# A change to a kernel

A Trainium2 kernel in Tile. Each change is traced through the code before it is run; then its result is given, and at the end why.

## The inputs

From the reference program:

~~~python
D_MODEL = 1024
BATCH = 1
SEQ = 256
DEPTH = 2
GRID_W = 64
CTX_LEN = 256
N_MIXERS = 2
N_EVEN = (DEPTH + 1) // 2
N_ODD = DEPTH // 2
CHUNK = 128
A_WIDTH = D_MODEL
A_GROUPS = 16
A_GROUP_CH = A_WIDTH // A_GROUPS
HEAD_DIM = 64
N_Q_HEADS = D_MODEL // HEAD_DIM
N_KV_HEADS = 4
Q_PER_KV = N_Q_HEADS // N_KV_HEADS
QKV_WIDTH = (N_Q_HEADS + 2 * N_KV_HEADS) * HEAD_DIM
WINDOW = 128
BLOCK = 128
ROPE_BASE = 10000.0
D_FF = (7 * D_MODEL) // 2
N_EXPERTS = 8
TOP_K = 2
EPS = 1e-6
NEG_INF = -1e30
kernel_name = 'hybrid_chunkmlp_swa_moe_dit'
_first_inputs = setup_inputs
_narrow_inputs = setup_inputs
~~~

The reference program's inputs, by name, type and shape:

~~~text
x: float32 [1, 256, 1024]
c: float32 [1, 1024]
ctx: float32 [1, 256, 1024]
c_ctx: float32 [1024]
ada_w: float32 [2, 1024, 6144]
ada_b: float32 [2, 6144]
norm_g: float32 [2, 2, 1024]
final_g: float32 [1024]
a_w_in: float32 [1, 1024, 2048]
a_v_g: float32 [1, 1024]
a_v_b: float32 [1, 1024]
a_w_s: float32 [1, 16, 128, 128]
a_b_s: float32 [1, 16, 128]
a_w_out: float32 [1, 1024, 1024]
b_w_qkv: float32 [1, 1024, 1536]
b_sink: float32 [1, 16]
b_w_out: float32 [1, 1024, 1024]
ffn_w_gate: float32 [1, 1024, 3584]
ffn_w_up: float32 [1, 1024, 3584]
ffn_w_down: float32 [1, 3584, 1024]
moe_w_router: float32 [1, 1024, 8]
moe_w_gate: float32 [1, 8, 1024, 3584]
moe_w_up: float32 [1, 8, 1024, 3584]
moe_w_down: float32 [1, 8, 3584, 1024]
~~~

## The kernel

This version passes the check below. Parts that the changes do not touch are left out, as marked.

~~~python
import numpy as np
import concourse.bass as bass
import concourse.tile as tile
from concourse import mybir
import concourse._compat as _compat
def _quiet(msg, *args, **kwargs):
    pass
_compat.warn_once_per_call_stack = _quiet
_compat.log.warn_once_per_call_stack = _quiet
F32 = mybir.dt.float32
F32R = mybir.dt.float32r
I32 = mybir.dt.int32
# ... lines 13 to 15 left out
PSUM = bass.MemoryType.PSUM
P = 128
D = 1024
DT = D // P
# ... lines 20 to 25 left out
NE = 8
# ... lines 27 to 70 left out
PARTS = {"S": (64, 1), "M": (32, 3)}
SLOTCAP = [P if m == "L" else PARTS[m][0] * PARTS[m][1] for m in MODES]
# ... lines 73 to 75 left out
def constants():
# ... lines 77 to 79 left out
    def add(name, a):
        nonlocal off
        a = np.asarray(a, np.float32).reshape(P, -1)
        CST[name] = (off, off + a.shape[1])
        off += a.shape[1]
# ... lines 85 to 92 left out
    for m, (n, k) in PARTS.items():
# ... lines 94 to 114 left out
def body(tc, nc, I, out, dbg=None):
# ... lines 116 to 118 left out
    V, A, PE = nc.vector, nc.scalar, nc.tensor
    from contextlib import ExitStack
    top = ExitStack()
    with top:
        con = top.enter_context(pool(name="con", bufs=1))
# ... lines 124 to 129 left out
        def s2t(dt=F32):
            return ph.tile([P, 512], dt, name="s2", bufs=S2)
        def wtile():
            return ph.tile([P, UNIT], F32R, name="w", bufs=4)
        def wpair():
            return [wtile() for _ in range(2)]
        def mm_ps(dt=F32):
            return psp.tile([P, 512], dt, name="mm", bufs=6)
        def tp_ps(dt=F32):
            return psp.tile([P, 512], dt, name="tp", bufs=2)
        def split(hi, lo, src):
            A.copy(hi, src)
            V.tensor_sub(lo, src, hi)
        def load_unit(src, shape):
            return fill(wst.tile([P, UNIT], F32, name="wst", bufs=3), src, shape)
        def view(t, shape):
            return t[:, :shape[0] * shape[1]].rearrange("p (a b) -> p a b", b=shape[1])
        def fill(t, src, shape):
            v = view(t, shape)
            cur["dma"] = nc.sync.dma_start(v, src).ins
            return v
        def weights(src, shape, load, pair, pieces):
            v = load(src, shape)
            hi, lo = (view(t, shape) for t in pair())
            size = shape[0] * shape[1] // pieces
            m = size // shape[1]
            for a in range(0, shape[0], max(m, 1)):
                w = min(shape[1], size)
                for b in range(0, shape[1], w):
# ... lines 159 to 172 left out
        class Stream:
# ... lines 174 to 178 left out
            def prepare(self, pair):
                src, shape, *pieces = self.units.pop(0)
                self.ready.append(weights(src, shape, self.how[0], pair, pieces[0] if pieces else self.pieces))
# ... lines 182 to 189 left out
        def by_rows(W, r0, k, c0, n):
            return W[r0:r0 + k * P, c0:c0 + n].rearrange("(k p) n -> p k n", p=P), (k, n)
# ... lines 192 to 204 left out
        cst = con.tile([P, SHORT], F32, name="cst")
        cst2 = hp.tile([P, CONST.shape[1] - SHORT], F32, name="cst2")
# ... lines 207 to 213 left out
        cc = s2t()[0:32, :P]
# ... lines 215 to 218 left out
        vec = s2t()[:, :P]
        nc.sync.dma_start(vec[0:96, :], I["ada_b"].rearrange("l (k p) -> (l k) p", p=P))
        nc.sync.dma_start(vec[96:128, :], I["norm_g"].rearrange("l n (k p) -> (l n k) p", p=P))
        sinkb = con.tile([P, NQ], F32, name="sinkb")
        fgrow = con.tile([DT, P], F32, name="fgrow")
        nsink = con.tile([P, NQ], F32, name="nsink")
        maskr = hp.tile([P, 2, P], F32R, name="maskr")
        wr = con.tile([P, DT, NE], F32, name="wr")
        def later_inputs():
            with tc.issue_after(cur["dma"]):
                nc.sync.dma_start(wr, I["moe_w_router"][0].rearrange("(k p) e -> p k e", p=P))
                nc.sync.dma_start(cst2, I["consts"][:, SHORT:])
                nc.sync.dma_start(sinkb, I["b_sink"].to_broadcast([P, NQ]))
# ... lines 232 to 240 left out
        epst = con.tile([P, 2], F32, name="epst")
# ... lines 242 to 246 left out
        A.activation(epst[:, 1:2], epst[:, 0:1], AF.Silu)
        warm = s2t()
        V.memset(warm, 0.0)
        wp = mm_ps()
# ... lines 251 to 256 left out
        cs = s2t()[0:32, :P]
# ... lines 258 to 263 left out
        def conditions():
            A.activation(cs[0:16, :], cc[0:16, :], AF.Silu)
            pt = tp_ps()
            PE.transpose(pt[:, 0:16], cs[0:16, :], ident[0:16, 0:16])
            V.tensor_copy(cT32[:, :, 0:2], pt[:, 0:16].rearrange("p (s k) -> p k s", s=2))
        def vectors():
            pt = tp_ps()
            PE.transpose(pt[:, 0:P], vec, ident)
            V.tensor_copy(vecT, pt[:, 0:P])
        def biases():
            pt = tp_ps()
            PE.transpose(pt[:, 0:32], cc, ident[0:32, 0:32])
            V.tensor_copy(bsT, pt[:, 0:32])
        def tokens_transposed(c):
            for h in range(2):
                pt = mm_ps() if h else tp_ps()
# ... lines 280 to 283 left out
                if c >= 2:
                    A.copy(dst, src)
                else:
                    cur["tt"] = V.tensor_copy(dst, src).ins
        firsts = [t[:, i * UNIT:(i + 1) * UNIT] for t in (bp.tile([P, SLOT], F32, name="b16", bufs=NB) for _ in range(2))
                  for i in range(2)][:NFIRST]
        def dense_load(src, shape):
            return fill(firsts.pop(0), src, shape) if firsts else load_unit(src, shape)
        vv = slot(F32, "p (t c) -> p t c", t=4)
        rB0 = hp.tile([P, T], F32, name="rb", bufs=1)
        r0 = con.tile([P, 3, 4], F32, name="r0")
        half = con.tile([P, 4], F32, name="half")
        V.memset(half, -0.5)
        def rpow(out_, in_):
            nc.gpsimd.tensor_tensor(out_, in_, half[:, :in_.shape[-1]], op=OP.pow)
        def squares(c):
            A.activation(vv[:, c, :], xtok[c], AF.Square, accum_out=r0[:, 0, c:c + 1])
        def first_scale(i):
            cs_ = slice(2 * i, 2 * i + 2)
            V.tensor_scalar(r0[:, 1, cs_], r0[:, 0, cs_], 1.0 / D, EPS, op0=OP.mult, op1=OP.add)
            rpow(r0[:, 2, cs_], r0[:, 1, cs_])
            dg = s2t()
# ... lines 306 to 308 left out
            pr = mm_ps()
# ... lines 310 to 317 left out
        identr = con.tile([P, P], F32R, name="identr")
        V.tensor_copy(identr, ident)
        modT = [con.tile([P, 48, 2], F32, name=f"modT{l}") for l in range(2)]
        G = [[con.tile([P, DT, 2], F32, name=f"G{l}{n}") for n in range(2)] for l in range(2)]
        g2row = con.tile([P, D], F32, name="g2row")
        def diagonals(column, m):
            dg = s2t()
# ... lines 325 to 327 left out
        def ada_first():
            sv = I["ada_w"][0].rearrange("(k p) (m d c) -> p k m d c", p=P, m=6, d=DT)
            for d in range(DT):
# ... lines 331 to 334 left out
                ps = mm_ps()
# ... lines 336 to 339 left out
                ev = s2t()
                V.tensor_copy(ev[:, :256], ps[:, :256])
                yield
                pt = tp_ps()
# ... lines 344 to 351 left out
                yield d
        def ada(l, cg):
            ps = mm_ps()
            for k in range(DT):
                u = load_unit(I["ada_w"][l, k * P:(k + 1) * P, cg * UNIT:(cg + 1) * UNIT].unsqueeze(1), (1, UNIT))
# ... lines 357 to 359 left out
                if k < DT - 1:
                    yield
            ev = s2t()
            V.tensor_copy(ev, ps)
            pt = tp_ps()
# ... lines 365 to 376 left out
            yield
        def ada_sum(l, pairs):
# ... lines 379 to 384 left out
            def finish(ps, b0):
                ev = s2t()
                V.tensor_copy(ev, ps)
                pt = tp_ps()
# ... lines 389 to 405 left out
            for pair in pairs:
                for w in range(2):
                    acc_ = [s2t() for _ in range(2)]
                    for kh in range(2):
# ... lines 410 to 417 left out
                        yield
                        n += 1
                        ready(n)
                    def sums(pair=pair, w=w, acc_=acc_):
                        if w == 0:
                            waiting[pair] = mm_ps()
# ... lines 424 to 426 left out
                    todo.append((n + ADA - 1, sums))
# ... lines 428 to 440 left out
        HS = (slice(0, 256), slice(256, 512))
        def stat(d, h):
            if d == 0:
                if h not in nst:
                    t = s2t()
                    nst.update({i: [t[:, HS[i]]] for i in range(2)})
                A.activation(nst[h][0], hT(0, h), AF.Square)
                return
            sq = s2t()[:, :256]
            A.activation(sq, hT(d, h), AF.Square)
# ... lines 451 to 454 left out
        def rtok(h):
            ps = mm_ps()
# ... lines 457 to 461 left out
            r = con.tile([P, 2, 2], F32, name="rn", bufs=2)
            V.tensor_scalar(r[:, 0, :], ps[:, 0:2], 1.0 / D, EPS, op0=OP.mult, op1=OP.add)
            rpow(r[:, 1, :], r[:, 0, :])
            return r[:, 1, :]
        def rnorm(h, r):
            dg = s2t()
            for c in range(2):
                cur["dg"] = V.tensor_scalar(dg[:, c * P:(c + 1) * P], ident, r[:, c:c + 1], None, op0=OP.mult).ins
            pr = mm_ps()
# ... lines 471 to 474 left out
        def modulated(l, n, d, h, rb):
            tmp = s2t()
            V.tensor_mul(tmp[:, :256], hT(d, h), rb)
            hn = s2t()[:, :256]
            A.activation(hn, tmp[:, :256], AF.Identity, bias=mod(l, 3 * n, d, h), scale=G[l][n][:, d, h:h + 1])
            return hn
        def hn_tiles():
            return [slot(F32R, "p (d t) -> p d t", d=DT) for _ in range(2)]
# ... lines 483 to 487 left out
        def project(hi, lo, evict, nfeed=0, look=1):
            ps = {}
            def mm(t, k):
                if k == 0:
                    ps[t] = mm_ps()
                ts = slice(t * P, (t + 1) * P)
# ... lines 494 to 502 left out
        def project_heads(hi, lo, toks, evict, after_k=None):
            u = stream.take()
            ps = {}
            def mm(t, k):
                if k == 0:
                    ps[t] = mm_ps()
                ts = slice(t * P, (t + 1) * P)
# ... lines 510 to 527 left out
        plan = [by_rows(Win, 512 * kh, 4, c0, 512) for c0 in (1024, 1536, 0, 512) for kh in range(2)]
# ... lines 529 to 534 left out
        plan += [by_rows(Wq, 0, 8, c0, 256) for c0 in (0, 256, 1024, 1280, 512, 768)]
# ... lines 536 to 547 left out
        vs_hi, vs_lo = (slot(F32R, "p (t c) -> p t c", t=4) for _ in range(2))
        ut = side_slot(F32, "p (t c) -> p t c", t=4)
        first = ada_first()
        def first_norm(d, h):
            t = s2t()
            tmp, hn = t[:, :256], t[:, 256:]
            V.tensor_mul(tmp, hT(d, h), rB0[:, HS[h]])
            A.activation(hn, tmp, AF.Identity, bias=mod(0, 0, d, h), scale=G[0][0][:, d, h:h + 1])
            split(hn_hi[:, d, HS[h]], hn_lo[:, d, HS[h]], hn)
        def first_project(evict):
# ... lines 558 to 560 left out
            def products(k, h):
                for t in (2 * h, 2 * h + 1):
                    if k == 0:
                        ps[t] = mm_ps()
                    ts = slice(t * P, (t + 1) * P)
# ... lines 566 to 578 left out
        def gelu_v(h):
            def f(t, ps):
                A.activation(vv[:, t, 512 * h:512 * h + 512], ps, AF.Gelu_apprx_tanh)
            return f
        def gelu_u(h):
            def f(t, ps):
                A.activation(ut[:, t, 512 * h:512 * h + 512], ps, AF.Gelu_apprx_tanh)
# ... lines 586 to 592 left out
        vgb, vbb = vgv[:, 0:D], vgv[:, D:2 * D]
        nc.sync.dma_start(vgb, I["a_v_g"].to_broadcast([P, D]))
        nc.sync.dma_start(vbb, I["a_v_b"].to_broadcast([P, D]))
        mv = con.tile([P, 4, 4], F32, name="bmv")
        for t in range(4):
            stt = con.tile([P, 2, 6], F32, name="bst", bufs=2)
# ... lines 599 to 612 left out
        for b in range(4):
            pt = tp_ps()
# ... lines 615 to 617 left out
        def spatial(d):
            ps = mm_ps().rearrange("p (g n c) -> p g n c", g=2, n=4)
            for g2 in range(2):
                g = 2 * d + g2
                cs_ = slice(64 * g, 64 * g + 64)
# ... lines 623 to 627 left out
        def gated(d):
            pt = tp_ps()
# ... lines 630 to 642 left out
        def out_proj(a, l, i, both, hooks, nfeed=0, each=None):
            full = slice(0, T) if both else HS[0]
            hs = (0, 1) if both else (0,)
            def mm(ps, u, d, k, sl):
                ds_ = slice((d % 2) * P, (d % 2) * P + P)
# ... lines 648 to 655 left out
            for b in range(2):
                u = stream.take(ahead_)
                feed(nfeed)
                ps = [mm_ps() for _ in range(2)]
# ... lines 660 to 662 left out
                for d2 in range(2):
                    for h in hs:
                        done(ps[d2], 2 * b + d2, h)
            u = []
            ps = [mm_ps() for _ in range(4)]
            for h in hs:
                for d in range(4, DT):
# ... lines 670 to 678 left out
                    if h == hs[-1] and d - 4 in hooks:
# ... lines 680 to 700 left out
        def ffn_down(a, hooks):
            u = []
            for run in (((0,), (1,)) if hooks else ((0, 1),)):
                sl = slice(HS[run[0]].start, HS[run[-1]].stop)
                for d in range(DT):
# ... lines 706 to 709 left out
                    with behind("dg"):
                        wh, wl = u[d // 4]
                        ps = mm_ps()
                        ds_ = slice(d % 4 * P, d % 4 * P + P)
# ... lines 714 to 724 left out
        for g in range(7):
            a = slot(F32R, "p (i f t) -> p i f t", i=2, f=4)
            sg = {}
            def gate_up_mm(ps, u, f, k, sl):
                fs = slice(f * P, f * P + P)
                mm3(ps[:, sl], u[0][:, k, fs], u[1][:, k, fs], hn_hi[:, k, sl], hn_lo[:, k, sl], k == 0, k == DT - 1)
            def evict(which, f, ps):
                if which == "g":
                    sg[f] = s2t()
                    A.activation(sg[f], ps, AF.Silu)
# ... lines 735 to 737 left out
            for which in ("g", "u"):
                if g == 0 and which == "g":
                    u = []
                    ps = []
                    for fh in range(2):
                        u.append(stream.take(TK[fh]))
                        ps += [mm_ps() for _ in range(2)]
# ... lines 745 to 758 left out
                for fh in range(2):
                    u = stream.take(2)
                    feed(FEED.get((g, which, fh), 1))
                    for f2 in range(2):
                        ps = mm_ps()
                        for k in range(DT):
                            gate_up_mm(ps, u, f2, k, slice(0, T))
# ... lines 766 to 770 left out
        vt = g2row.rearrange("p (t c) -> p t c", t=4)
# ... lines 772 to 778 left out
        def rope(ps, c, nh):
            w = nh * 64
            t1 = s2t()
            t2 = s2t()
            co = C("cos")[:, c * 64:c * 64 + 64]
            si = C("sin")[:, c * 64:c * 64 + 64]
            V.tensor_mul(t1[:, :w].rearrange("p (h e) -> p h e", e=64), ps[:, :w].rearrange("p (h e) -> p h e", e=64),
                         co.unsqueeze(1).to_broadcast([P, nh, 64]))
# ... lines 787 to 789 left out
            for b in range(2):
                for a in range(2):
                    V.tensor_mul(tv[:, :, a, b, :], pv[:, :, a, 1 - b, :],
                                 sv[:, a, b, :].unsqueeze(1).to_broadcast([P, nh, 16]))
            V.tensor_add(t1[:, :w], t1[:, :w], t2[:, :w])
            return t1[:, :w]
        def k_evict(t, ps):
            k = rope(ps, t, NKV) if t < 2 else ps[:, 0:256]
            kk = k.rearrange("p (h e) -> p h e", e=64)
            ks = [s2t(F32R).rearrange("p (h a e) -> p h a e", h=NKV, a=2) for _ in range(2)]
            A.copy(ks[0][:, :, 0, :], kk)
            A.copy(ks[0][:, :, 1, :], kk)
            for i in range(2):
                V.tensor_sub(ks[1][:, :, i, :], kk, ks[0][:, :, 0, :])
            for i in range(2):
                pt = tp_ps(F32R)
# ... lines 806 to 810 left out
                else:
                    A.copy(kT[:, i, :, t * P:(t + 1) * P], src)
        def v_evict(t, ps):
            A.copy(vt[:, t, :], ps[:, :256])
        def q_evict(kvh):
            def f(t, ps):
                q = rope(ps, t, 4).rearrange("p (h e) -> p h e", e=64)
                qs = s2t(F32R).rearrange("p (h a e) -> p h a e", h=4, a=2)
                A.copy(qs[:, :, 0, :], q)
                V.tensor_sub(qs[:, :, 1, :], q, qs[:, :, 0, :])
                pt = tp_ps(F32R)
                for h in range(4):
                    PE.transpose(pt[:, h * P:h * P + P], qs[:, h, :, :].rearrange("p a e -> p (a e)"), identr)
                A.copy(qT[kvh][:, :, t * P:(t + 1) * P], pt.bitcast(F32).rearrange("p (h t) -> p h t", h=4))
            return f
        def scores(b, g):
            kvh, qc = batches[b]
            if g == 0:
# ... lines 829 to 831 left out
                else:
                    pp[b] = [s2t() for h4 in range(4)]
            p_ = pp[b][2 * g:2 * g + 2]
            mx = con.tile([P, 6, 2], F32, name="mx", bufs=6)
            sc = {}
            for i in range(2):
                ps = mm_ps()
# ... lines 839 to 842 left out
                ks_ = slice((1 - qc) * P, (2 - qc) * P)
                PE.matmul(ps[:, ks_], identr, maskr[:, qc, :], start=False, stop=True)
                V.tensor_reduce(mx[:, 0, i:i + 1], ps, axis=AX.X, op=OP.max, negate=True)
            hs = slice(4 * kvh + 2 * g, 4 * kvh + 2 * g + 2)
            V.scalar_tensor_tensor(mx[:, 2, :], mx[:, 0, :], 0.125, nsink[:, hs], op0=OP.mult, op1=OP.min)
            V.tensor_add(mx[:, 3, :], sinkb[:, hs], mx[:, 2, :])
            for i in range(2):
                A.activation(p_[i], sc[i], AF.Exp, bias=mx[:, 2, i:i + 1], scale=0.125,
                             accum_out=mx[:, 4, i:i + 1])
            A.activation(mx[:, 3, :], mx[:, 3, :], AF.Exp)
            V.tensor_add(mx[:, 4, :], mx[:, 4, :], mx[:, 3, :])
            V.reciprocal(mx[:, 5, :], mx[:, 4, :])
            for i in range(2):
# ... lines 856 to 858 left out
                elif h4 in SCACT:
                    A.activation(p_[i], p_[i], AF.Copy, scale=mx[:, 5, i:i + 1])
                else:
                    V.tensor_scalar(p_[i], p_[i], mx[:, 5, i:i + 1], None, op0=OP.mult)
        def transposed(b, h4):
            pt = mm_ps() if h4 in TMM else tp_ps()
            for kc in range(4):
                PE.transpose(pt[:, kc * P:kc * P + P], pp[b][h4][:, kc * P:kc * P + P], ident)
            pr, par = divmod(h4, 2)
            dst = pTs[:, b % 2, :, par, pr, :]
            src = pt.rearrange("p (k q) -> p k q", k=4)
            if h4 in TACT:
                A.copy(dst, src)
            else:
                V.tensor_copy(dst, src)
        def values(b):
            kvh, qc = batches[b]
            pT = pTs[:, b % 2]
            ps = mm_ps()
# ... lines 878 to 881 left out
            qs_ = slice(qc * P, (qc + 1) * P)
            split(oT[:, 0, 2 * kvh:2 * kvh + 2, qs_], oT[:, 1, 2 * kvh:2 * kvh + 2, qs_],
# ... lines 884 to 894 left out
        def query_products(i):
# ... lines 896 to 899 left out
            ts = slice(t * P, (t + 1) * P)
            later[i] = mm_ps()
# ... lines 902 to 917 left out
        class Expert:
            def __init__(self, mode, col, arrays, e=None):
                self.mode, self.col, self.arrays, self.e = mode, col, arrays, e
                self.ya = None
            def slice(self, which, r0, k, c0, n, long=False):
                W = I["moe_w_" + which][0]
                rows_ = "(p k)" if long else "(k p)"
                if self.e is not None:
                    return W[self.e][r0:r0 + k * P, c0:c0 + n].rearrange(f"{rows_} n -> p k n", p=P)
                w = W[bass.ds(slot_expert(self.col), 1), r0:r0 + k * P, c0:c0 + n]
                if long:
                    return w.rearrange("e (p k) n -> (e p) k n", p=P)
                return w.rearrange("e (k p) n -> p (e k) n", p=P)
            def long(self, w):
                return self.mode != "M" or w == 1024
# ... lines 933 to 938 left out
        def expert_units(exs):
            last = None
            for ex in exs:
                c0 = 0
                for w in CH:
                    k = 2 * 1024 // w
                    for which in ("gate", "up"):
                        for r0 in range(0, D, k * P):
                            yield ex, (which, r0, k, c0, w), (k, w)
                    if last is not None:
                        yield from down_units(*last)
                    last = ex, c0, w
                    c0 += w
            yield from down_units(*last)
        def down_units(ex, c0, w):
            for r0 in range(c0, c0 + w, 2 * P):
                yield ex, ("down", r0, 2, 0, D, ex.long(w)), (2, D)
        SIZES = {"xgb": 2 * UNIT, "sg": UNIT // 2}
        def fill_halves(tiles, src, shape):
            k, n = shape
            return [fill(t, src[:, k // 2 * i:k // 2 * (i + 1)], (k // 2, n)) for i, t in enumerate(tiles)]
        def in_halves(v):
            k = v.shape[1] // 2
# ... lines 962 to 969 left out
        def source(u):
            ex, what, shape = u
            return ex.slice(*what), shape
# ... lines 973 to 977 left out
        def stages():
            i = len(loaded)
            split_ends = max((j for j, u in enumerate(units) if u[0].mode == "L"), default=0)
            while True:
                for n in CYCLE:
                    if n == "wd" and (i <= split_ends or "rest" in cur):
                        continue
                    if i < LEAVE.get(n, i + 1):
                        i += 1
                        yield n
# ... lines 988 to 994 left out
        def stage_load(n, u, behind_):
            src, shape = source(u)
            with tc.issue_after(last_early) if behind_ else ExitStack():
                if n == "hx":
                    return fill_halves(early["hx"], src, shape)
                if n in early:
                    return in_halves(fill(early[n], src, shape))
                p = {"wst": wst, "wst3": cur.get("wst3"), "wd": mp}[n]
                return in_halves(fill(p.tile([P, UNIT], F32, name=n, bufs=BUFS[n]), src, shape))
        class Halves:
# ... lines 1005 to 1008 left out
            def half(self):
                if self.raw is None:
                    u = self.units.pop(0)
                    self.raw = [moe_load(u), u[2], u[0].mode]
                v, (k, n), mode = self.raw
# ... lines 1014 to 1016 left out
                if mode != "L":
# ... lines 1018 to 1022 left out
                size = k // 2 * n
                hi, lo = (t[:, j * size:(j + 1) * size].rearrange("p (a b) -> p a b", b=n) for j in range(2))
# ... lines 1025 to 1029 left out
            def take(self):
                self.ahead(2)
                r = [self.ready.pop(0) for _ in range(2)]
                self.ahead(LH)
                return r
        def raw_row(u, k):
            m = u[0].shape[1]
            return u[k // m][:, k % m, :]
        def row(u, k):
            m = u[0][0].shape[1]
# ... lines 1040 to 1042 left out
        wrg = con.tile([P, DT, NE], F32, name="wrg")
        wrb = con.tile([P, 2, NE], F32, name="wrb")
        ws = s2t()[:, :DT * NE].rearrange("p (k e) -> p k e", k=DT)
        V.tensor_mul(ws, wr, modT[1][:, 24:32, 0:1].to_broadcast([P, DT, NE]))
        V.tensor_mul(wrg, wr, G[1][1][:, :, 0:1].to_broadcast([P, DT, NE]))
        V.tensor_reduce(wrb[:, 0, :], ws.rearrange("p k e -> p e k"), axis=AX.X, op=OP.add)
        pb = mm_ps()
        PE.matmul(pb[:, :NE], ones, wrb[:, 0, :], start=True, stop=True)
        V.tensor_copy(wrb[:, 1, :], pb[:, :NE])
        lgp = mm_ps()
        acct = {(c, h): s2t() for c in range(2) for h in range(2)}
        def acc(c, h):
            return sums[:, c, 512 * h:512 * h + 512]
        def token_major(h):
            for c in range(2):
                pt = tp_ps()
                for d in range(4):
                    PE.transpose(pt[:, d * P:d * P + P], hT(4 * h + d, 0)[:, c * P:(c + 1) * P], ident)
                A.copy(acct[c, h], pt)
# ... lines 1062 to 1071 left out
        def keep_warm(n):
            ps = mm_ps()
            with tc.issue_after(cur["pe"]):
                for i in range(n):
                    PE.matmul(ps, identr, identr.unsqueeze(1).to_broadcast([P, 4, P]), start=True, stop=True)
# ... lines 1077 to 1080 left out
        lg = con.tile([P, 2, NE], F32, name="lg")
        side = ph.tile([P, 4096], F32, name="side", bufs=1)
        early["side0"], early["side1"] = side[:, :UNIT], side[:, UNIT:]
        sums = early["side1"].rearrange("p (c d) -> p c d", c=2)
# ... lines 1085 to 1100 left out
        rank = con.tile([P, 2, NE], F32, name="rank")
        routed = con.tile([P, 4, 2, NE], F32, name="routed")
        pos, sel, selr, gates = (routed[:, i] for i in range(4))
        low = C("lower").rearrange("p (a b) -> p a b", a=NE).unsqueeze(1).to_broadcast([P, 2, NE, NE])
        other = lg.unsqueeze(2).to_broadcast([P, 2, NE, NE])
        mine = lg.unsqueeze(3).to_broadcast([P, 2, NE, NE])
        ta = s2t()[:, :4 * NE * NE].rearrange("p (c a b) -> p c a b", c=2, a=NE)
# ... lines 1108 to 1112 left out
        before, tied = ta[:, :, :, NE:], ta[:, :, :, :NE]
        V.tensor_tensor(tied, other, mine, op=OP.is_equal)
        V.tensor_tensor(before, other, mine, op=OP.is_gt)
        V.tensor_mul(tied, tied, low)
        V.tensor_reduce(rank, ta, axis=AX.X, op=OP.add)
        V.tensor_scalar(sel, rank, 1.5, None, op0=OP.is_lt)
        V.scalar_tensor_tensor(selr, rank, 1.5, rt.unsqueeze(2).to_broadcast([P, 2, NE]), op0=OP.is_lt, op1=OP.mult)
        g2ps = [mm_ps() for _ in range(2)]
        with tc.issue_after(cur["pe"]):
            for m in range(2):
                cur["pe"] = PE.matmul(g2ps[m], ones, gains[m], start=True, stop=True).ins
            for m in range(2):
                A.copy(g2row[:, 512 * m:512 * m + 512], g2ps[m])
        keep_warm(WARM[0])
        pp_ = mm_ps()
# ... lines 1128 to 1131 left out
        mosti = con.tile([P, 1], I32, name="mosti")
        ordi = con.tile([P, NE], I32, name="ordi")
        capE = con.tile([P, NE], F32, name="capE")
        slots = con.tile([P, 4, 2, NE], F32, name="slots")
        def gating():
            rs = con.tile([P, 2, 4], F32, name="rs")
            V.tensor_reduce(rs[:, :, 0], lg, axis=AX.X, op=OP.max, negate=True)
            for c in range(2):
                A.activation(gates[:, c, :], lg[:, c, :], AF.Exp, bias=rs[:, c, 0:1], scale=1.0)
            yield
# ... lines 1142 to 1144 left out
            V.tensor_mul(gates, gates, rs[:, :, 2:3].to_broadcast([P, 2, NE]))
            pc = tp_ps()
            PE.matmul(pc[:, 0:8], ones, sel[:, 0, :], start=True, stop=False)
            PE.matmul(pc[:, 0:8], ones, sel[:, 1, :], start=False, stop=True)
            yield
            cnt = con.tile([P, NE], F32, name="cnt")
            V.tensor_copy(cnt, pc[:, 0:8])
            ranks = con.tile([P, NE], F32, name="ranks")
            low = C("lower").rearrange("p (a b) -> p a b", a=NE)
            tb = s2t()[:, :2 * NE * (NE - 1)].rearrange("p (a b) -> p a b", a=NE)
            less, tied = tb[:, :, :NE - 1], tb[:, :, NE - 1:]
            theirs = cnt[:, 1:].unsqueeze(1).to_broadcast([P, NE, NE - 1])
            own = cnt.unsqueeze(2).to_broadcast([P, NE, NE - 1])
# ... lines 1158 to 1162 left out
            yield
            M = con.tile([P, NE, NE], F32, name="M")
            V.tensor_tensor(M, ranks.unsqueeze(1).to_broadcast([P, NE, NE]),
                            C("slotrank").unsqueeze(2).to_broadcast([P, NE, NE]), op=OP.is_equal)
            tm = s2t().rearrange("p (a s e) -> p a s e", a=NE, s=NE)
            V.tensor_tensor(tm, routed.rearrange("p q c e -> p (q c) e").unsqueeze(2).to_broadcast([P, NE, NE, NE]),
                            M.unsqueeze(1).to_broadcast([P, NE, NE, NE]), op=OP.mult)
            V.tensor_reduce(slots.rearrange("p q c s -> p (q c) s"), tm, axis=AX.X, op=OP.add)
            yield
            t = s2t()
            t1, t2 = (t[:, i * 64:i * 64 + 64].rearrange("p (a b) -> p a b", a=NE) for i in range(2))
            o = t[:, 128:128 + NE]
            V.tensor_tensor(t1, M, C("iota")[:, :NE].unsqueeze(1).to_broadcast([P, NE, NE]), op=OP.mult)
            V.tensor_reduce(o, t1, axis=AX.X, op=OP.add)
            V.tensor_copy(ordi, o)
            V.tensor_tensor(t2, M.rearrange("p s e -> p e s"), C("slotcap").unsqueeze(1).to_broadcast([P, NE, NE]), op=OP.mult)
            V.tensor_reduce(capE, t2, axis=AX.X, op=OP.add)
            yield
# ... lines 1181 to 1185 left out
        def one_hot(oh, ex, value, n=P):
# ... lines 1187 to 1189 left out
        def gather(ex, first=False):
            if ex.mode != "L":
                yield from gather_raw(ex, first)
                return
            oh = s2t()[:, :2 * P].rearrange("p (c s) -> p c s", c=2)
            one_hot(oh, ex, 2)
            for _ in range(GY):
                yield
# ... lines 1198 to 1201 left out
            for d0 in range(0, DT, n):
                tmp = s2t()[:, :n * P]
                ps = mm_ps() if first and d0 % 4 else tp_ps()
                for a in range(n):
                    for c in range(2):
                        h, d = divmod(d0 + a, 4)
                        PE.matmul(ps[:, a * P:(a + 1) * P], acct[c, h][:, d * P:(d + 1) * P], oh[:, c, :],
                                  start=(c == 0), stop=(c == 1))
                yield
                for a in range(n):
# ... lines 1212 to 1214 left out
                    else:
                        A.activation(dst, src, AF.Identity, bias=b, scale=g)
                tmp = tmp.rearrange("p (d s) -> p d s", s=P)
                A.copy(xg[:, 0, d0:d0 + n, :], tmp)
# ... lines 1219 to 1221 left out
                yield
# ... lines 1223 to 1225 left out
        def low(xg, d0, tmp):
            n = tmp.shape[1]
            V.tensor_sub(xg[:, 1, d0:d0 + n, :], tmp, xg[:, 0, d0:d0 + n, :])
        def gather_raw(ex, first):
            n = SLOTCAP[ex.col]
            oh = s2t()[:, :2 * n].rearrange("p (c s) -> p c s", c=2)
            one_hot(oh, ex, 2, n)
            for _ in range(GY):
                yield
            ex.tile = ph.tile([P, UNIT], F32, name="w", bufs=4)
            ex.xg = ex.tile[:, :DT * n].rearrange("p (d s) -> p d s", d=DT)
            for d0 in range(0, DT, 4):
                ps = tp_ps()
                for d in range(d0, d0 + 4):
                    for c in range(2):
                        h, i = divmod(d, 4)
                        PE.matmul(ps[:, (d - d0) * n:(d - d0 + 1) * n], acct[c, h][:, i * P:(i + 1) * P], oh[:, c, :],
                                  start=(c == 0), stop=(c == 1))
                yield
# ... lines 1245 to 1247 left out
        def back_raw(ex):
            dg = s2t().rearrange("p (a c t) -> p a c t", a=2, c=2)
# ... lines 1250 to 1252 left out
            for _ in range(GY):
                yield
            pt = tp_ps()
            PE.matmul(pt, ones, dg.rearrange("p a c t -> p (a c t)"), start=True, stop=True)
            yield
            k = PARTS[ex.mode][1]
            ex.oht = ex.tile[:, UNIT - 256 * k:].rearrange("p (k t) -> p k t", k=k)
            held = s2t()
            A.copy(held, pt)
            for i in range(k):
                V.scalar_tensor_tensor(ex.oht[:, i, :], held[:, :256], C("place" + ex.mode)[:, i:i + 1], held[:, 256:],
                                       op0=OP.is_equal, op1=OP.mult)
        def scaled_rows(ex, ps, d0, k, n, first):
            for d in range(k):
# ... lines 1267 to 1269 left out
                else:
                    A.activation(dst, src, AF.Identity, bias=b, scale=g)
        def gather_back(ex):
            if ex.mode != "L":
                yield from back_raw(ex)
                return
            oh = s2t(F32R)[:, :2 * P].rearrange("p (c s) -> p c s", c=2)
            one_hot(oh, ex, 1)
            for _ in range(GY):
                yield
            ex.oht = s2t(F32R)[:, :2 * P]
            pt = tp_ps(F32R)
            for c in range(2):
                PE.transpose(pt[:, c * P:(c + 1) * P], oh[:, c, :], identr)
            yield
            A.copy(ex.oht, pt[:, :2 * P].bitcast(F32))
            ex.gs = con.tile([P, 1], F32, name="gs", bufs=2)
            pg = tp_ps()
            for c in range(2):
                PE.matmul(pg[:, :NE], oh[:, c, :].bitcast(F32), ex.arrays[3][:, c, :], start=(c == 0), stop=(c == 1))
            yield
            V.tensor_copy(ex.gs, pg[:, ex.col:ex.col + 1])
        RB = {}
        for ex in order:
            ex.arrays = [(slots if ex.col else routed)[:, i] for i in range(4)]
        for _ in gather(order[0], True):
# ... lines 1296 to 1306 left out
        def raw_banks(ex, w):
            n, k = PARTS[ex.mode]
            size = D * n // P
            per = 512 // size
            banks = [mm_ps() for _ in range(-(-k // per))]
            place = [(banks[t // per], size * (t % per), t % per == 0, t % per == per - 1 or t == k - 1) for t in range(k)]
            hw = w * n // P
            views = [b.rearrange("p (t x) -> p t x", x=size)[:, :min(per, k - per * i), :hw] for i, b in enumerate(banks)]
            return place, views
        def columns(place, xs, wrow, n, start, stop):
            w = wrow.shape[-1] * n // P
            for (ps, c0, first, last), x in zip(place, xs):
                for g in range(P // n):
                    PE.matmul(ps[n * g:n * g + n, c0:c0 + w], x, wrow[:, w * g:w * g + w],
                              start=start and first, stop=stop and last)
        def gate_up(ex, w, steps=()):
            per = 2 * 1024 // w
            raw = ex.mode != "L"
            if raw:
                place, ps = raw_banks(ex, w)
                n, nt = PARTS[ex.mode]
            else:
                ps = [mm_ps() for _ in range(w // 512)]
            steps = list(steps)
            units_left = DT // per
            for k0 in range(0, DT, per):
                for _ in range(-(-len(steps) // units_left)):
                    steps.pop(0)()
                units_left -= 1
                u = unit()
                for k in range(k0, k0 + per):
                    start, stop = k == 0, k == DT - 1
                    if raw:
                        columns(place, [ex.xg[:, k, n * t:n * t + n] for t in range(nt)], raw_row(u, k - k0), n, start, stop)
                        continue
                    wh, wl = row(u, k - k0)
                    for c in range(w // 512):
                        cs_ = slice(512 * c, 512 * c + 512)
                        mm3(ps[c], ex.xg[:, 0, k, :], ex.xg[:, 1, k, :], wh[:, cs_], wl[:, cs_], start, stop)
            return ps
        def transposed_rows(ex, w):
            a = RB["sg"]
            def block_of(c0, f):
                if not ex.long(w):
                    return a[:, c0 + f * P:c0 + (f + 1) * P]
                f0 = c0 + f // 2 * 2 * P
                return a[:, f0:f0 + 2 * P].rearrange("p (i two) -> p two i", two=2)[:, f % 2, :]
            if ex.mode == "L":
                at = RB["at"].rearrange("p i (f s) -> p i f s", s=P)
                def block(b):
                    pt = tp_ps()
                    for f in range(4):
                        PE.transpose(pt[:, f * P:f * P + P], block_of(512 * b, f), ident)
                    split(at[:, 0, 4 * b:4 * b + 4, :], at[:, 1, 4 * b:4 * b + 4, :], pt.rearrange("p (f s) -> p f s", f=4))
                return [lambda b=b: block(b) for b in range(w // 512)], at
            n, k = PARTS[ex.mode]
            nb = w * n // P // P
            size = D * n // P
            blocks = [(t, f) for t in range(k) for f in range(nb)]
            at = {}
            def some_blocks(bs):
                pt = tp_ps()
                dst = s2t()[:, :len(bs) * P]
                for i, (t, f) in enumerate(bs):
                    PE.transpose(pt[:, i * P:i * P + P], block_of(size * t, f), ident)
                    at[t, f] = dst[:, i * P:i * P + P].rearrange("p (h s) -> p h s", s=n)
                A.copy(dst, pt[:, :len(bs) * P])
            return [lambda b=b: some_blocks(blocks[b:b + 4]) for b in range(0, len(blocks), 4)], at
        def down(ex, j, w, at):
            nf = w // P
            raw = ex.mode != "L"
            if raw:
                n, nt = PARTS[ex.mode]
                nb = nf * n // P
            if ex.ya is None:
                if raw:
                    ex.place, ex.ya = raw_banks(ex, D)
                else:
                    ex.ya = [mm_ps() for _ in range(2)]
            for f in range(nf):
                if f % 2 == 0:
                    u = unit()
                start, stop = (j, f) == (0, 0), (j, f) == (len(CH) - 1, nf - 1)
                if raw:
                    columns(ex.place, [at[t, f % nb][:, f // nb, :] for t in range(nt)], raw_row(u, f % 2), n, start, stop)
                    continue
                wh, wl = row(u, f % 2)
                for c in range(2):
                    cs_ = slice(512 * c, 512 * c + 512)
                    mm3(ex.ya[c], at[:, 0, f, :], at[:, 1, f, :], wh[:, cs_], wl[:, cs_], start, stop)
        def scaled(ex):
            if ex.mode == "L":
                ys = [s2t() for _ in range(2)]
                for c, y in enumerate(ys):
# ... lines 1401 to 1421 stand in the diff
                if ex.mode == "L":
                    for h in range(2):
                        split(RB["yh"][:, h, 0], RB["yh"][:, h, 1], y[h])
                        yield
# ... lines 1426 to 1431 stand in the diff
                        scattered(ps, ex, y, a)
                    else:
                        for c in range(2):
                            for i in range(2):
                                PE.matmul(ps[c], ex.oht[:, c * P:(c + 1) * P], RB["yh"][:, a, i], start=(i == 0), stop=(i == 1))
                    yield
                    for b in range(2):
                        c, h = (a, b) if ex.mode != "L" else (b, a)
                        V.tensor_add(acc(c, h), acct[c, h] if initial else acc(c, h), ps[b])
                    yield
            extras.append(steps())
        def broadcast_row(dst, column):
            for m in range(2):
                dg = diagonals(column, m)
                yield
                yield
                pb = tp_ps()
                PE.matmul(pb, ones, dg, start=True, stop=True)
                yield
                V.tensor_copy(dst[:, 512 * m:512 * m + 512], pb)
        def output_tiles():
            t = ph.tile([P, UNIT], F32, name="w", bufs=4)
            RB["fg"], RB["junk"] = t[:, :D], t[:, D:]
            pt = tp_ps()
            PE.transpose(pt[:, 0:DT], fgrow, ident[0:DT, 0:DT])
            yield
            fgT = con.tile([P, DT], F32, name="fgT")
            V.tensor_copy(fgT, pt[:, 0:DT])
            yield from broadcast_row(RB["fg"], lambda d: fgT[:, d:d + 1])
            RB["out"] = ph.tile([P, 2, D], F32, name="w", bufs=4)
            RB["fs"] = con.tile([P, 2, 8], F32, name="fs")
        def normalized(c, each=lambda h: None):
            fs, o = RB["fs"], RB["out"]
            for h in range(2):
                each(h)
                A.activation(RB["junk"][:, 512 * c:512 * c + 512], acc(c, h), AF.Square, accum_out=fs[:, c, h:h + 1])
            V.tensor_scalar(fs[:, c, 4:5], fs[:, c, 0:1], 1.0 / D, EPS, op0=OP.mult, op1=OP.add)
            V.scalar_tensor_tensor(fs[:, c, 5:6], fs[:, c, 1:2], 1.0 / D, fs[:, c, 4:5], op0=OP.mult, op1=OP.add)
            rpow(fs[:, c, 7:8], fs[:, c, 5:6])
        def written(c):
            fs, o = RB["fs"], RB["out"]
            for h in range(2):
                hs = slice(512 * h, 512 * h + 512)
                V.scalar_tensor_tensor(o[:, c, hs], acc(c, h), fs[:, c, 7:8], RB["fg"][:, hs], op0=OP.mult, op1=OP.mult)
                nc.sync.dma_start(out[0, c * P:(c + 1) * P, hs], o[:, c, hs])
        def chunk(ex, j, w, pend):
            steps, at = transposed_rows(pend[0], pend[2]) if pend is not None else ((), None)
            ps = gate_up(ex, w, steps)
            if "sg" not in RB:
                RB["sg"] = mp.tile([P, 1024], F32, name="sg", bufs=1)
                RB["at"] = mp.tile([P, 2, 1024], F32R, name="at", bufs=1)
            if ex.mode == "L":
                a = [RB["sg"][:, 512 * i:512 * i + 512] for i in range(len(ps))]
            else:
                a = [RB["sg"][:, 512 * i:512 * i + 512].rearrange("p (t x) -> p t x", x=D * PARTS[ex.mode][0] // P)
                     [:, :p.shape[1], :p.shape[2]] for i, p in enumerate(ps)]
            for x, p in zip(a, ps):
                A.activation(x, p, AF.Silu)
            ps = gate_up(ex, w)
            for x, p in zip(a, ps):
                V.tensor_mul(x, x, p)
            if pend is not None:
                down(*pend, at)
                if pend[1] == len(CH) - 1:
                    if "yh" not in RB:
                        RB["yh"] = mp.tile([P, 2, 2, 512], F32R, name="yh", bufs=1)
                    combine(pend[0], pend[0] is order[0])
        def run(exs):
            pend = None
            for i, ex in enumerate(exs):
                for j, w in enumerate(CH):
                    if j == 1:
                        extras.append(gather_back(ex))
                        if i == NE - 1 and ex is order[-1]:
                            extras.append(output_tiles())
                    if j == 2 and i + 1 < len(exs):
                        extras.append(gather(exs[i + 1]))
                    chunk(ex, j, w, pend)
                    pend = ex, j, w
            steps, at = transposed_rows(ex, w)
# ... lines 1512 to 1523 stand in the diff
            ps = {(c, h): tp_ps() if h else mm_ps() for c in range(2) for h in range(2)}
            for c in range(2):
                scattered([ps[c, h] for h in range(2)], ex, y, c)
            for c in range(2):
                normalized(c, lambda h: V.tensor_add(acc(c, h), acc(c, h), ps[c, h]))
            for c in range(2):
                written(c)
        over = nc.values_load(mosti[0:1, 0:1], min_val=0, max_val=1)
        with tc.If(over > 0):
            cur["rest"] = True
            past = con.tile([P, 2, NE], F32, name="past")
            V.tensor_sub(past, pos, capE.unsqueeze(1).to_broadcast([P, 2, NE]))
            rest = [Expert("L", e, [past, sel, selr, gates], e) for e in range(NE)]
            moe_stream.units = list(expert_units(rest))
            with tc.manual_schedule(engines=MOE):
                for _ in gather(rest[0]):
                    pass
                run(rest)
                combine(rest[-1], False)
                extras.append(output_tiles())
                while extras:
                    for _ in extras.pop(0):
                        pass
                for c in range(2):
                    normalized(c)
                for c in range(2):
                    written(c)
        extra.__exit__(None, None, None)
        moe.__exit__(None, None, None)
_INS = ["x", "c", "ctx", "c_ctx", "ada_w", "ada_b", "norm_g", "final_g", "a_w_in", "a_v_g", "a_v_b", "a_w_s", "a_b_s",
        "a_w_out", "b_w_qkv", "b_sink", "b_w_out", "ffn_w_gate", "ffn_w_up", "ffn_w_down", "moe_w_router", "moe_w_gate",
        "moe_w_up", "moe_w_down"]
def kernel(**inputs):
    import concourse.bacc as _bacc
    from concourse.bass_utils import run_bass_kernel_spmd as _run
    nc = _bacc.Bacc("TRN2", target_bir_lowering=False, num_devices=1, dynamic_dma_scratch_size=1024)
    arrays = {f"in_{n}_dram": np.ascontiguousarray(inputs[n]) for n in _INS}
    arrays["in_consts_dram"] = CONST
    I = {n: nc.dram_tensor(f"in_{n}_dram", arrays[f"in_{n}_dram"].shape, F32, kind="ExternalInput").ap()
         for n in _INS + ["consts"]}
    out = nc.dram_tensor("out_0_dram", (1, 256, D), F32, kind="ExternalOutput").ap()
    with tile.TileContext(nc) as tc:
        body(tc, nc, I, out)
    r = _run(nc, [arrays], core_ids=[0])
    return r.results[0]["out_0_dram"]
~~~

## The check

Each version is built for the chip and then run in the instruction-level simulator with its race detector on. The run must end, and the outputs must be finite and agree with the reference within bounds. A version can fail by a data race, a semaphore race, a deadlock, NaN or inf, wrong values, a read of memory that it has not written, or a refusal by the build. The simulator fills memory that was never written with NaN and refuses most reads of bytes that still belong to an earlier tile. Tile gives a tile its slot at its first write; tiles of one tag take their slots in the order in which the code first writes them, while other ready work may be reordered; a deadlock over slots is found when the kernel is built. The race detector takes semaphore waits and drains, with what follows from them, as order. Queue order serves between TensorE's matmuls and transposes, except in the row-tile case below; on another engine it does not order a compute instruction's write after an earlier compute instruction's read, whatever the distance. It also counts as data races, when nothing orders them, two engines on one PSUM bank and 32-partition quadrant, reads included; two matmuls from different row tiles of one tiling mode into one bank and quadrant; and two Pool instructions in which different Q7 cores both read or both write the same 16 partitions, the cores being counted from each operand's start partition. A wait on an engine's compute instruction covers its earlier compute instructions. Most reads of SBUF or PSUM bytes last written under another tensor's name are refused, padding included.

## Change 1, to the kernel above

~~~diff
--- before.py
+++ after.py
@@ -1401,21 +1401,37 @@
                     V.scalar_tensor_tensor(y, ex.ya[c], ex.gs, g2row[:, 512 * c:512 * c + 512], op0=OP.mult, op1=OP.mult)
                 return ys
             n, k = PARTS[ex.mode]
-            ys = [s2t() for _ in range(k)]
+            size = D * n // P
+            per = 512 // size
+            tiles = [s2t() for _ in range(-(-k // per))]
+            ys = [tiles[i // per][:, size * (i % per):size * (i % per) + size] for i in range(k)]
             for (ps, c0, _, _), y in zip(ex.place, ys):
-                if n == 64:
-                    for h in range(2):
-                        hs = slice(64 * h, 64 * h + 64)
-                        V.tensor_mul(y[hs, :], ps[hs, :], g2row[hs, 512 * h:512 * h + 512])
-                else:
-                    V.tensor_mul(y.rearrange("p (a b) -> p a b", a=2),
-                                 ps[:, c0:c0 + 256].unsqueeze(1).to_broadcast([P, 2, 256]), g2quarter)
+                for q in range(P // n):
+                    hs = slice(n * q, n * q + n)
+                    if n == 64:
+                        V.tensor_mul(y[hs, :], ps[hs, :], g2row[hs, size * q:size * q + size])
+                if n < 64:
+                    V.tensor_mul(y, ps[:, c0:c0 + size], g2quarter)
             return ys
         def scattered(ps, ex, ys, c):
+            n = PARTS[ex.mode][0]
+            per = 512 * P // (D * n)
             for i, y in enumerate(ys):
-                for h in range(2):
-                    hs = slice(64 * h, 64 * h + 64)
-                    PE.matmul(ps[h], ex.oht[hs, i, c * P:(c + 1) * P], y[hs, :], start=(i == 0), stop=(i == len(ys) - 1))
+                for q in range(P // n):
+                    hs = slice(n * q, n * q + n)
+                    c0 = c % per * y.shape[-1]
+                    PE.matmul(ps[q][:, c0:c0 + y.shape[-1]], ex.oht[hs, i, c * P:(c + 1) * P], y[hs, :],
+                              start=(i == 0 and c0 == 0), stop=(i == len(ys) - 1 and c % per == per - 1))
+        def quarters(ex, y):
+            ps = [tp_ps() if q % 2 else mm_ps() for q in range(4)]
+            for c in range(2):
+                scattered(ps, ex, y, c)
+                yield
+            for q in range(4):
+                qs_ = slice(256 * q, 256 * q + 256)
+                V.tensor_add(sums[:, :, qs_], sums[:, :, qs_], ps[q].rearrange("p (c x) -> p c x", c=2))
+                if q % 2:
+                    yield
         def combine(ex, initial):
             y = scaled(ex)
             def steps():
@@ -1426,6 +1442,9 @@
                 else:
                     yield
                     yield
+                if ex.mode == "M":
+                    yield from quarters(ex, y)
+                    return
                 for a in range(2):
                     ps = [tp_ps(), mm_ps()]
                     if ex.mode != "L":
@@ -1512,12 +1531,11 @@
             for step in steps:
                 step()
             down(*pend, at)
-        g2quarter = con.tile([P, 2, 256], F32, name="g2quarter")
-        V.memset(g2quarter, 0.0)
+        g2quarter = con.tile([P, 256], F32, name="g2quarter")
         with tc.manual_schedule(engines=MOE):
             extras.append(gating())
             for q in range(4):
-                A.copy(g2quarter[32 * q:32 * q + 32, q % 2, :], g2row[32 * q:32 * q + 32, 256 * q:256 * q + 256])
+                A.copy(g2quarter[32 * q:32 * q + 32, :], g2row[32 * q:32 * q + 32, 256 * q:256 * q + 256])
             run(order)
             ex = order[-1]
             y = scaled(ex)
~~~

### Trace

1. The hunks, in order.
- `scaled`: `ys` become views of width `size = D*n//P` packed `per = 512//size` to an `s2` tile; the `M` multiply becomes [128,256] against a 2-D `g2quarter`.
- `scattered`: loops over `P // n` partition groups in place of 2 halves, writes `ps[q][:, c0:c0+width]`, with new `start`/`stop`.
- `quarters`: new; four PSUM tiles (`mm`, `tp`, `mm`, `tp`), eight groups of matmuls, four adds into `sums`.
- `combine`: mode `M` goes to `quarters` and returns.
- `g2quarter`: shape [128,256], memset removed, four ScalarE copies retargeted.

2. Numbers. Mode S: n=64, k=1, size=512, per=1, one tile. Mode M: n=32, k=3, size=256, per=2, `-(-3//2)` = 2 tiles; ys[0]=tiles[0][:,0:256], ys[1]=tiles[0][:,256:512], ys[2]=tiles[1][:,0:256]. `raw_banks(ex, D)` gives places (bank0, c0=0), (bank0, 256), (bank1, 0), so `ps[:, c0:c0+256]` matches each y in shape. The `s2` demand falls from 3 tiles to 2.

3. Mode S unchanged? `scaled`: q=0,1, `hs` 0:64 and 64:128, `g2row[hs, 512q:512q+512]`, identical to the old lines. `scattered`: per = 512·128//(1024·64) = 1, c0 = 0, start = (i==0), stop = (i==last and c%1==0), output `ps[q][:, 0:512]`. The instruction stream is the same as before.

4. `g2quarter` without its memset: is any unwritten byte read? Copies q=0..3 write partitions 0:32, 32:64, 64:96, 96:128, all 256 columns, under the name `g2quarter`. The only printed reader is `V.tensor_mul(y, ps[:, c0:c0 + size], g2quarter)`, which reads exactly those 128×256 elements, traced in `run(order)` after the copies. The ScalarE-to-VectorE dependency is on an ordinary tile, which Tile tracks. Partition group q holds gain columns 256q..256q+256, and `columns` writes `ps[32g:32g+32, c0:c0+256]` from `wrow[:, 256g:256g+256]`, so gain and data columns agree. The instruction has one PSUM input and one SBUF input, which is legal on VectorE. The memset carried only a write-after-write edge to the copies.

5. Unwritten half of tiles[1]: columns 256:512 are never written; `y[hs, :]` for ys[2] spans 0:256 only. No read reaches them.

6. `scattered` for M: per = 65536//32768 = 2, width 256. First trip c=0: c0=0; i=0 has start=True for q=0..3, each into its own tile `ps[q]`; i=1,2 accumulate; stop needs c%2==1, so False. Last trip c=1: c0=256; start False for every i; stop at i=2. Question: does the c=1, i=0 matmul add onto stale data in columns 256:512? The Trainium skill, "PSUM — Partial Sum Buffer", states that a first matmul clears the written-bits over the whole 2 KiB bank in the quadrants it writes, and that a later group on disjoint columns then overwrites. The output here has 128 partitions (lhsT free size 128), so all four quadrants are cleared, and c=0 sets bits only on columns 0:256. c=1, i=0 overwrites; i=1,2 add. Each `ps[q]` is a live tile with its own bank, so no other start intervenes across the `yield`. The same page states that matmuls complete in program order.

7. Row tiles. The operands `ex.oht[32q:32q+32, i, ...]` and `y[32q:32q+32, :]` both start at partition 0, 32, 64 or 96. The Trainium skill, "TensorE: Matmul & The Clock Gate", gives tile positions at 0/32/64/96 matching the operands' start partitions and measures four row tiles of K=32; its unsupported-quadrant remark stands in a table of column groups, and these outputs start at partition 0. Do two row tiles share a bank? Row tile q writes only `ps[q]`: row 0 → mm slot A, row 32 → tp slot 0, row 64 → mm slot B, row 96 → tp slot 1. Four live tiles, four banks. On slot reuse, the next writer waits for the release, which follows the VectorE add, which waited for the matmuls.

8. Values. Old: two halves h, contraction over 64 rows; y on groups with q%2=a was nonzero only in column block a, so output columns 512h+256a received rows of group q=2h+a alone. New: `ps[q]` columns 256c..256c+256 hold Σ_i oht[32q:32q+32,i,tokens c]ᵀ·y_i[32q:32q+32], the same terms without the zeros. `ps[q].rearrange("p (c x) -> p c x", c=2)` is [128,2,256] and `sums[:, :, 256q:256q+256]` is [128,2,256]; chunk and column agree for q=0 (0:256) through q=3 (768:1024). Both column halves of each bank are written before the read.

9. The `initial` case. `quarters` reads `sums` directly, not `acct`. `initial` is `pend[0] is order[0]`; the printed lines do not give its mode, since `MODES` is left out. Experts combine in order and the first one writes all four `acc(c, h)` regions from `acct`.

10. The tail. `scattered([ps[c, h] for h in range(2)], ex, y, c)` passes two tiles; an M expert last would index `ps[2]`. Which mode `order[-1]` has is left out, and the printed lines do not settle it. In the `tc.If` block all experts are `"L"`, so `quarters` is not reached there.

11. PSUM slots. `mm` has 6, `tp` has 2; `quarters` holds two of each, against one and one per trip before. `combine` is called after `down(*pend, at)` in chunk j=0 of the next expert; `scaled` reads `ex.ya` at once and frees those banks. During chunk j=1 of an M expert: its `ya` is first written in `down` at the end of that chunk (2 banks), each `gate_up` holds 2 banks, quarters 2: 2+2+2 = 6 at most with `ya` or with gate and up overlapping, and gate banks are freed by the Silu on ScalarE independently. For L and S experts `ya` is 2 and 1, gate_up at most 2: again within 6.

12. `tp` cycle? Both slots are held from c=0 to the adds: yields fall after c=0, c=1, q=1, q=3. Between c=0 and c=1 the main stream may issue `some_blocks` or `block`, whose `pt = tp_ps()` needs a slot; under `tc.manual_schedule(engines=MOE)` a transpose placed on TensorE before the c=1 matmuls would wait for a release that needs those matmuls. The `steps` of `transposed_rows` are popped in the first `gate_up` of a chunk, once per unit at the earliest units. The extras begin with two empty yields, and the code that advances `extras` (`unit`) and `CH` are left out, so whether a `tp_ps()` writer lands inside that window cannot be counted. The printed lines show an exposure, not a cycle.

13. Neighbours on VectorE. The four adds touch disjoint columns of `sums`; against earlier experts' adds they are tile dependencies that Tile orders. Space: `g2quarter` shrinks by 1 KiB per partition.

14. Weighing. No printed line yields a certain fault. The riskiest new access is the start-less c=1 group in each bank, closed by `start=(i == 0 and c0 == 0)` on a 128-partition output; the row-tile conflict is closed by `ps[q]`. The open risk is a slot deadlock on `tp` (step 12), then the mode of the last expert (step 10). The forecast is a pass.

Verdict before the run: it passes the check (chance of passing: 66 in 100).

### Result

The version passed the check. It also gave the right result on a Trainium2 chip.

## Why change 1 passed

A near version failed with a data race:

~~~text
PsumBankConflict: PSUM bank conflict (core 0): PE WRITE(tp_10595) and the earlier PE WRITE(tp_10595) both use PSUM bank 7, partitions 0-31, and nothing orders them: the earlier instruction is PE instruction #6599 and engine PE is only synchronized with PE instructions through #6548. PSUM collision: two Tensor Engine matmuls from different row tiles (stationary operands at SBUF partitions 0 and 32, tiling mode 32x128) write the same PSUM bank quadrant (partitions 0-127 and 0-127) without ordering. The PE array runs different row tiles of one tiling mode concurrently; on trn2 this is NRT error 1004 (PSUM_COLLISION) at 4 or more fp32 columns per matmul and silently wrong sums at 1-2 columns.
[cut]
~~~

From that version to this one (the hunks that bear on the fault; one other is left out):

~~~diff
--- before.py
+++ after.py
@@ -1407,16 +1407,30 @@
             ys = [tiles[i // per][:, size * (i % per):size * (i % per) + size] for i in range(k)]
             for (ps, c0, _, _), y in zip(ex.place, ys):
-                V.tensor_mul(y, ps[:, c0:c0 + size], g2part[ex.mode])
+                for q in range(P // n):
+                    hs = slice(n * q, n * q + n)
+                    if n == 64:
+                        V.tensor_mul(y[hs, :], ps[hs, :], g2row[hs, size * q:size * q + size])
+                if n < 64:
+                    V.tensor_mul(y, ps[:, c0:c0 + size], g2quarter)
             return ys
         def scattered(ps, ex, ys, c):
             n = PARTS[ex.mode][0]
-            w = D * n // P
-            quads = [q for b in range(512 // w) for q in range(b, P // n, 512 // w)]
+            per = 512 * P // (D * n)
             for i, y in enumerate(ys):
-                for q in quads:
+                for q in range(P // n):
                     hs = slice(n * q, n * q + n)
-                    h, c0 = divmod(w * q, 512)
-                    PE.matmul(ps[h][:, c0:c0 + w], ex.oht[hs, i, c * P:(c + 1) * P], y[hs, :],
-                              start=(i == 0 and c0 == 0), stop=(i == len(ys) - 1 and c0 + w == 512))
+                    c0 = c % per * y.shape[-1]
+                    PE.matmul(ps[q][:, c0:c0 + y.shape[-1]], ex.oht[hs, i, c * P:(c + 1) * P], y[hs, :],
+                              start=(i == 0 and c0 == 0), stop=(i == len(ys) - 1 and c % per == per - 1))
+        def quarters(ex, y):
+            ps = [tp_ps() if q % 2 else mm_ps() for q in range(4)]
+            for c in range(2):
+                scattered(ps, ex, y, c)
+                yield
+            for q in range(4):
+                qs_ = slice(256 * q, 256 * q + 256)
+                V.tensor_add(sums[:, :, qs_], sums[:, :, qs_], ps[q].rearrange("p (c x) -> p c x", c=2))
+                if q % 2:
+                    yield
         def combine(ex, initial):
             y = scaled(ex)
@@ -1429,4 +1443,7 @@
                     yield
                     yield
+                if ex.mode == "M":
+                    yield from quarters(ex, y)
+                    return
                 for a in range(2):
                     ps = [tp_ps(), mm_ps()]
~~~

The most fragile place was the PSUM destination of the new K=32 matmuls in `scattered`. The deciding rule is given in the message. The Trainium skill, "PSUM — Partial Sum Buffer", states it too: matmuls from different row tiles may not write one bank at once, and software has to keep them apart.

The near version placed partition group q with `h, c0 = divmod(w * q, 512)`. For mode M, w = 256, so q=0 went to `ps[0]` columns 0:256 and q=1 to `ps[0]` columns 256:512. q=2 and q=3 shared `ps[1]` in the same way. `quads` was [0, 2, 1, 3], which spaces such a pair apart on the queue but adds no wait. The message fits q=0 and q=1: stationary operands at partitions 0 and 32, mode 32x128, one tile `tp_10595`. That tile is likely the `tp_ps()` of `ps = [tp_ps(), mm_ps()]`. Disjoint columns do not help, because both outputs span partitions 0-127 of bank 7.

Here `quarters` allocates four tiles, and `scattered` writes `ps[q][:, c0:c0 + y.shape[-1]]` with `c0 = c % per * y.shape[-1]`. A bank is shared by the two token chunks of one row tile, never by two row tiles. The passing kernel was protected the same way: its 64-row halves each wrote their own `ps[h]`.

The trace in hindsight. Step 7 decided it: row tile q writes only `ps[q]`, so four tiles take four banks. Step 6 closed the start-less c=1 group.

Step 11 holds. In `chunk` the Silu reads the gate tiles before the second `gate_up` writes the up tiles, so the up tiles can take the slots that the gate tiles free. With 2 `ya` tiles, 2 tiles of one `gate_up` and 2 of `quarters`, the need stays at 6.

Step 4 is false in "The memset carried only a write-after-write edge to the copies". The memset also wrote the zeros that the old multiply read in the half of `g2quarter` that no copy filled. Removing it is safe because the copies fill all of the new [128,256] tile.

Steps 9, 10 and 12 rested on left-out lines. The build found no slot deadlock, which settles step 12. It indexed no `ps[2]` in the tail, so the last expert is not M. Correct values settle step 9.

To carry over. When a change narrows a contraction so that matmul operands start at partitions 0, 32, 64 and 96, list the PSUM tile that each row tile writes, and confirm that no two row tiles of one tiling mode share a bank and quadrant with nothing ordering them, even on disjoint columns. Columns of a bank may be shared by groups of the same row tile; groups open at once in one bank and quadrant must not each use `start`: here only the first matmul there does.
